# Filler matmuls for TensorE where the recurrence passes from one half-head unit to the next

A Trainium2 kernel in raw Bass, reviewed for correctness before it was run.

## The reference

~~~python
import functools
import jax, jax.numpy as jnp
from jax import lax
import numpy as np
D_MODEL = 1024
BATCH = 1
SEQ = 1024
DEPTH = 1
DEC_BATCH = 8
DEC_SEQ = 4
PAST_LEN = 1024
PAGE_SIZE = 128
N_HEADS = 8
HEAD_DIM = 64
KV_HEADS = 4
ATT_WIDTH = N_HEADS * HEAD_DIM
IDX_HEADS = 8
IDX_DIM = 64
TOPK_MAX = 256
Q_BLOCK = 128
HG_HEADS = 4
HG_KDIM = 128
HG_VDIM = 128
HG_KWIDTH = HG_HEADS * HG_KDIM
HG_VWIDTH = HG_HEADS * HG_VDIM
HG_CHUNK = 64
D_FF = 2816
ROPE_THETA = 10000.0
NORM_EPS = 1e-6
_SEGMENTS = (ATT_WIDTH, KV_HEADS * HEAD_DIM, KV_HEADS * HEAD_DIM,
             IDX_HEADS * IDX_DIM, IDX_DIM, IDX_HEADS,
             HG_KWIDTH, HG_KWIDTH, HG_VWIDTH, HG_VWIDTH,
             D_MODEL, D_MODEL)
IN_COLS = sum(_SEGMENTS)
kernel_name = 'hybrid_dsa_hgrn2_macaron_step'
F32 = jnp.float32
def _split_cols(p):
    out, start = [], 0
    for width in _SEGMENTS:
        out.append(p[..., start:start + width])
        start += width
    return out
def _rms_norm(x, g):
    xf = x.astype(F32)
    y = xf * lax.rsqrt(jnp.mean(xf * xf, axis=-1, keepdims=True) + NORM_EPS)
    return (y * g.astype(F32)).astype(x.dtype)
def _rope(x, pos):
    d = x.shape[-1]
    half = d // 2
    inv = ROPE_THETA ** (-jnp.arange(half, dtype=F32) * 2.0 / d)
    ang = pos.astype(F32)[:, None] * inv[None, :]
    cos = jnp.cos(ang)[None, :, None, :]
    sin = jnp.sin(ang)[None, :, None, :]
    xf = x.astype(F32)
    x1, x2 = xf[..., :half], xf[..., half:]
    return jnp.concatenate([x1 * cos - x2 * sin, x2 * cos + x1 * sin], axis=-1).astype(x.dtype)
def _swiglu(x, w_gate, w_up, w_down):
    return (jax.nn.silu(x @ w_gate) * (x @ w_up)) @ w_down
def _idx_scores(qi, wi, ki):
    s = jnp.einsum('bthd,bsd->bths', qi.astype(F32), ki.astype(F32)) * (IDX_DIM ** -0.5)
    return jnp.einsum('bths,bth->bts', jax.nn.relu(s), wi.astype(F32))
def _gather_rows(rows, idx):
    return jax.vmap(lambda r, i: r[i])(rows, idx)
def _sparse_attend(q, ks, vs, valid):
    b, t, h, d = q.shape
    qg = q.reshape(b, t, KV_HEADS, h // KV_HEADS, d)
    logits = jnp.einsum('btgrd,btkgd->btgrk', qg, ks).astype(F32) * (d ** -0.5)
    logits = jnp.where(valid[:, :, None, None, :], logits, -jnp.inf)
    p = jax.nn.softmax(logits, axis=-1).astype(vs.dtype)
    o = jnp.einsum('btgrk,btkgd->btgrd', p, vs)
    return o.reshape(b, t, h * d).astype(q.dtype)
def _dsa_prompt(q, k, v, qi, ki, wi):
    b, t, h, d = q.shape
    topk = min(TOPK_MAX, t // 4)
    nb = t // Q_BLOCK
    key_pos = jnp.arange(t)
    def blocks(a):
        return a.reshape((b, nb, Q_BLOCK) + a.shape[2:]).swapaxes(0, 1)
    def one_block(args):
        qb, qib, wib, pb = args
        sc = _idx_scores(qib, wib, ki)
        sc = jnp.where(key_pos[None, None, :] <= pb[None, :, None], sc, -jnp.inf)
        _, sel = lax.top_k(sc, topk)
        valid = sel <= pb[None, :, None]
        return _sparse_attend(qb, _gather_rows(k, sel), _gather_rows(v, sel), valid)
    out = lax.map(one_block, (blocks(q), blocks(qi), blocks(wi), key_pos.reshape(nb, Q_BLOCK)))
    return out.swapaxes(0, 1).reshape(b, t, h * d)
def _dsa_sample(q, k, v, qi, ki, wi, *, layer, cache_k, cache_v, cache_ik, page_table):
    db, tn = q.shape[:2]
    n_pages = page_table.shape[1]
    ps = cache_k.shape[2]
    past = n_pages * ps
    total = past + tn
    topk = min(TOPK_MAX, total // 4)
    ki_past = cache_ik[layer, page_table].reshape(db, past, IDX_DIM)
    ki_all = jnp.concatenate([ki_past.astype(ki.dtype), ki], axis=1)
    qpos = past + jnp.arange(tn)
    sc = _idx_scores(qi, wi, ki_all)
    sc = jnp.where(jnp.arange(total)[None, None, :] <= qpos[None, :, None], sc, -jnp.inf)
    _, sel = lax.top_k(sc, topk)
    valid = sel <= qpos[None, :, None]
    from_past = (sel < past)[..., None, None]
    sp = jnp.minimum(sel, past - 1)
    phys = jax.vmap(lambda pt, i: pt[i])(page_table, sp // ps)
    slot = sp % ps
    ns = jnp.clip(sel - past, 0, tn - 1)
    ks = jnp.where(from_past, cache_k[layer, phys, slot].astype(k.dtype), _gather_rows(k, ns))
    vs = jnp.where(from_past, cache_v[layer, phys, slot].astype(v.dtype), _gather_rows(v, ns))
    return _sparse_attend(q, ks, vs, valid)
def _gla_recurrence(q, k, v, logf, s0):
    b, t, h, kd = q.shape
    vd = v.shape[-1]
    c = HG_CHUNK if t % HG_CHUNK == 0 else t
    n = t // c
    def to_chunks(a):
        return a.astype(F32).reshape(b, n, c, h, a.shape[-1]).transpose(1, 0, 3, 2, 4)
    causal = jnp.tril(jnp.ones((c, c), dtype=bool))
    def step(S, inp):
        qc, kc, vc, gc = inp
        G = jnp.cumsum(gc, axis=2)
        o_inter = jnp.einsum('bhtk,bhkv->bhtv', qc * jnp.exp(G), S)
        diff = G[:, :, :, None, :] - G[:, :, None, :, :]
        decay = jnp.exp(jnp.where(causal[:, :, None], diff, -jnp.inf))
        A = jnp.einsum('bhtsk,bhsk->bhts', qc[:, :, :, None, :] * decay, kc)
        o = o_inter + jnp.einsum('bhts,bhsv->bhtv', A, vc)
        G_last = G[:, :, -1:, :]
        S = jnp.exp(G_last[:, :, 0, :])[..., None] * S + jnp.einsum('bhsk,bhsv->bhkv', kc * jnp.exp(G_last - G), vc)
        return S, o
    S, o = lax.scan(step, s0.astype(F32), (to_chunks(q), to_chunks(k), to_chunks(v), to_chunks(logf)))
    o = o.transpose(1, 0, 3, 2, 4).reshape(b, t, h, vd)
    return o, S
def _hgrn2_branch(hq, hf, hi, hg, lb, s0, hg_norm):
    b, t, _ = hq.shape
    q = jax.nn.silu(hq.astype(F32)).reshape(b, t, HG_HEADS, HG_KDIM) * (HG_KDIM ** -0.5)
    z = hf.astype(F32).reshape(b, t, HG_HEADS, HG_KDIM)
    lbh = lb.reshape(HG_HEADS, HG_KDIM)
    f = lbh + (1.0 - lbh) * jax.nn.sigmoid(z)
    k = (1.0 - lbh) * jax.nn.sigmoid(-z)
    v = hi.astype(F32).reshape(b, t, HG_HEADS, HG_VDIM)
    o, S = _gla_recurrence(q, k, v, jnp.log(f), s0)
    o = _rms_norm(o, hg_norm) * jax.nn.silu(hg.astype(F32).reshape(b, t, HG_HEADS, HG_VDIM))
    return o.reshape(b, t, HG_VWIDTH).astype(hq.dtype), S
def _layer(x, pos, attend, s0, lb, ffn1_norm, ffn1_w_gate, ffn1_w_up, ffn1_w_down, mix_norm, w_in,
           q_norm, k_norm, hg_norm, w_branch_attn, w_branch_hgrn, w_out,
           ffn2_norm, ffn2_w_gate, ffn2_w_up, ffn2_w_down):
    b, t, _ = x.shape
    x = x + 0.5 * _swiglu(_rms_norm(x, ffn1_norm), ffn1_w_gate, ffn1_w_up, ffn1_w_down)
    h = _rms_norm(x, mix_norm)
    q, k, v, qi, ki, wi, hq, hf, hi, hg, ga, gr = _split_cols(h @ w_in)
    q = _rope(_rms_norm(q.reshape(b, t, N_HEADS, HEAD_DIM), q_norm), pos)
    k = _rope(_rms_norm(k.reshape(b, t, KV_HEADS, HEAD_DIM), k_norm), pos)
    v = v.reshape(b, t, KV_HEADS, HEAD_DIM)
    qi = _rope(qi.reshape(b, t, IDX_HEADS, IDX_DIM), pos)
    ki = _rope(ki.reshape(b, t, 1, IDX_DIM), pos)[:, :, 0]
    wi = wi * (IDX_HEADS ** -0.5)
    att = attend(q, k, v, qi, ki, wi)
    rec, S = _hgrn2_branch(hq, hf, hi, hg, lb, s0, hg_norm)
    merged = jax.nn.sigmoid(ga) * (att @ w_branch_attn) + jax.nn.sigmoid(gr) * (rec @ w_branch_hgrn)
    x = x + merged @ w_out
    x = x + 0.5 * _swiglu(_rms_norm(x, ffn2_norm), ffn2_w_gate, ffn2_w_up, ffn2_w_down)
    return x, k, v, ki, S
def setup_inputs(seed: int = 0) -> dict:
    key = jax.random.key(seed)
    ks = jax.random.split(key, 26)
    n_pages = PAST_LEN // PAGE_SIZE
    n_used = DEC_BATCH * n_pages
    n_pool = n_used + max(1, n_used // 4)
    def nrm(k, shape, scale):
        return jax.random.normal(k, shape, F32) * scale
    def gain(k, shape):
        return 1.0 + 0.02 * jax.random.normal(k, shape, F32)
    page_table = jax.random.permutation(ks[6], n_pool)[:n_used].reshape(DEC_BATCH, n_pages).astype(jnp.int32)
    return {
        'x_prompt': nrm(ks[0], (BATCH, SEQ, D_MODEL), 1.0),
        'x_sample': nrm(ks[1], (DEC_BATCH, DEC_SEQ, D_MODEL), 1.0),
        'cache_k': nrm(ks[2], (DEPTH, n_pool, PAGE_SIZE, KV_HEADS, HEAD_DIM), 1.0),
        'cache_v': nrm(ks[3], (DEPTH, n_pool, PAGE_SIZE, KV_HEADS, HEAD_DIM), 1.0),
        'cache_idx_k': nrm(ks[4], (DEPTH, n_pool, PAGE_SIZE, IDX_DIM), 1.0),
        'state_hgrn': nrm(ks[5], (DEPTH, DEC_BATCH, HG_HEADS, HG_KDIM, HG_VDIM), 0.5),
        'page_table': page_table,
        'hg_lower_bound': nrm(ks[7], (DEPTH + 1, HG_KWIDTH), 0.1),
        'ffn1_norm': gain(ks[8], (DEPTH, D_MODEL)),
        'ffn1_w_gate': nrm(ks[9], (DEPTH, D_MODEL, D_FF), D_MODEL ** -0.5),
        'ffn1_w_up': nrm(ks[10], (DEPTH, D_MODEL, D_FF), D_MODEL ** -0.5),
        'ffn1_w_down': nrm(ks[11], (DEPTH, D_FF, D_MODEL), D_FF ** -0.5),
        'mix_norm': gain(ks[12], (DEPTH, D_MODEL)),
        'w_in': nrm(ks[13], (DEPTH, D_MODEL, IN_COLS), D_MODEL ** -0.5),
        'q_norm': gain(ks[14], (DEPTH, HEAD_DIM)),
        'k_norm': gain(ks[15], (DEPTH, HEAD_DIM)),
        'hg_norm': gain(ks[16], (DEPTH, HG_VDIM)),
        'w_branch_attn': nrm(ks[17], (DEPTH, ATT_WIDTH, D_MODEL), ATT_WIDTH ** -0.5),
        'w_branch_hgrn': nrm(ks[18], (DEPTH, HG_VWIDTH, D_MODEL), HG_VWIDTH ** -0.5),
        'w_out': nrm(ks[19], (DEPTH, D_MODEL, D_MODEL), D_MODEL ** -0.5),
        'ffn2_norm': gain(ks[20], (DEPTH, D_MODEL)),
        'ffn2_w_gate': nrm(ks[21], (DEPTH, D_MODEL, D_FF), D_MODEL ** -0.5),
        'ffn2_w_up': nrm(ks[22], (DEPTH, D_MODEL, D_FF), D_MODEL ** -0.5),
        'ffn2_w_down': nrm(ks[23], (DEPTH, D_FF, D_MODEL), D_FF ** -0.5),
    }
def reference(x_prompt, x_sample, cache_k, cache_v, cache_idx_k, state_hgrn, page_table, hg_lower_bound,
              ffn1_norm, ffn1_w_gate, ffn1_w_up, ffn1_w_down, mix_norm, w_in, q_norm, k_norm, hg_norm,
              w_branch_attn, w_branch_hgrn, w_out, ffn2_norm, ffn2_w_gate, ffn2_w_up, ffn2_w_down):
    lower_bounds = jnp.cumsum(jax.nn.softmax(hg_lower_bound.astype(F32), axis=0), axis=0)
    b, t = x_prompt.shape[:2]
    db, tn = x_sample.shape[:2]
    past_len = page_table.shape[1] * cache_k.shape[2]
    pos_prompt = jnp.arange(t)
    pos_sample = past_len + jnp.arange(tn)
    s0_prompt = jnp.zeros((b, HG_HEADS, HG_KDIM, HG_VDIM), F32)
    xp, xs = x_prompt, x_sample
    kp_l, vp_l, ikp_l, sp_l, ks_l, vs_l, iks_l, ss_l = [], [], [], [], [], [], [], []
    for l in range(DEPTH):
        w = (ffn1_norm[l], ffn1_w_gate[l], ffn1_w_up[l], ffn1_w_down[l], mix_norm[l], w_in[l],
             q_norm[l], k_norm[l], hg_norm[l], w_branch_attn[l], w_branch_hgrn[l], w_out[l],
             ffn2_norm[l], ffn2_w_gate[l], ffn2_w_up[l], ffn2_w_down[l])
        xp, kp, vp, ikp, sp = _layer(xp, pos_prompt, _dsa_prompt, s0_prompt, lower_bounds[l], *w)
        attend_sample = functools.partial(_dsa_sample, layer=l, cache_k=cache_k, cache_v=cache_v,
                                          cache_ik=cache_idx_k, page_table=page_table)
        xs, ksm, vsm, iksm, ssm = _layer(xs, pos_sample, attend_sample, state_hgrn[l], lower_bounds[l], *w)
        kp_l.append(kp); vp_l.append(vp); ikp_l.append(ikp); sp_l.append(sp.astype(x_prompt.dtype))
        ks_l.append(ksm); vs_l.append(vsm); iks_l.append(iksm); ss_l.append(ssm.astype(state_hgrn.dtype))
    return (xp, xs,
            jnp.stack(kp_l), jnp.stack(vp_l), jnp.stack(ikp_l), jnp.stack(sp_l),
            jnp.stack(ks_l), jnp.stack(vs_l), jnp.stack(iks_l), jnp.stack(ss_l))
_drawn_inputs = setup_inputs
def setup_inputs(seed=0):
    import zlib
    import numpy as np
    out = dict(_drawn_inputs(seed))
    spreads = {}
    factors = {'ffn1_norm': 5.712,
     'mix_norm': 2.728,
     'q_norm': 195.067,
     'k_norm': 27.711,
     'hg_norm': 26.901,
     'ffn2_norm': 29.979,
     'cache_k': 3.312,
     'cache_v': 3.433,
     'cache_idx_k': 3.528}
    for name, (base, spread) in spreads.items():
        noise = np.random.default_rng([zlib.crc32(name.encode()), seed]).standard_normal(out[name].shape)
        drawn = base * np.exp(spread * noise) if base else spread * noise
        out[name] = __import__('jax').numpy.asarray(drawn.astype(out[name].dtype))
    for name, factor in factors.items():
        out[name] = (out[name] * factor).astype(out[name].dtype)
    return out
~~~

## The kernel before

This version passed the check below.

Parts that the change does not touch are left out, as marked.

~~~python
import math
from contextlib import ExitStack
import numpy as np
import concourse.bass as bass
from concourse import mybir
from concourse.bass import DynSlice
F32 = mybir.dt.float32
F32R = mybir.dt.float32r
I32 = mybir.dt.int32
ACT = mybir.ActivationFunctionType
ALU = mybir.AluOpType
AX = mybir.AxisListType
P = 128
D = 1024
KD = D // P
SEQ = 1024
TILES = SEQ // P
TT = TILES + 1
DB, DT = 8, 4
NS = DB * DT
T = SEQ + NS
CH = 352
NCH = T // CH
TP = 1152
CHW = 384
CHUNK = [(0, 384), (384, 384), (768, 288)]
FF = 2816
NFF = FF // P
PAIRS = NFF // 2
EPS = 1e-6
UNIT = 1024
class Scope:
# ... lines 33 to 39 left out
    def __exit__(self, *a):
        self.blocks.close()
        for sem in self.cleared:
            self.nc.release_semaphore(sem)
# ... lines 44 to 46 left out
    def sb(self, name, shape, dt=F32, side=None, align=32):
        return self.stack.enter_context(self.nc.sbuf_tensor(f"{self.tag}_{name}", shape, dt, side=side, align_bytes=align))
    def ps(self, name, shape, dt=F32):
        return self.stack.enter_context(self.nc.psum_tensor(f"{self.tag}_{name}", shape, dt))
    def sem(self, name):
        self.sems.append(self.nc.alloc_semaphore(name=f"{self.tag}_{name}"))
# ... lines 53 to 59 left out
def split_product(nc, out, w_hi, w_lo, x_hi, x_lo, first, last):
    nc.tensor.matmul(out, w_hi, x_hi, start=first, stop=False)
    nc.tensor.matmul(out, w_hi, x_lo, start=False, stop=False)
    return nc.tensor.matmul(out, w_lo, x_hi, start=False, stop=last)
def idle_products(nc, out, ident, count):
    for _ in range(count):
        nc.tensor.matmul(out, ident[:, :], ident[:, :], start=True, stop=True)
RAW = 3
QS = 2 * NCH
OUTS_PER = NCH * KD
LOGS = "natural_log_exp_and_others"
# ... lines 71 to 84 left out
def feed_forward(nc, tag, xT, hhi, hlo, gain, w_gate, w_up, w_down, ident, ones, x_in=None, gain_row=None, next_gain=None,
                 y_out=None, constants=None, x_out=None, given=None, hand=None):
    HALF = KD // 2
    LAST = PAIRS - 1
    E0 = NCH if x_in is not None else 0
    S0 = NCH if x_in is not None else 1
    with Scope(nc, tag) as s:
# ... lines 92 to 586 left out
        def _(pe):
# ... lines 588 to 683 left out
            else:
                for e in range(S0, NCH):
                    sums(e)
                idle_products(nc, gu[:, 1, 1, 0:P], ident, 16)
                for q in range(3):
                    gate_up(0, q)
# ... lines 690 to 726 left out
HD = 64
HEADS, KV = 8, 4
CW = 256
SROW = P - NS
CHUNKS = [("v", 768, 0), ("q", 0, 0), ("hv", 2632, 0), ("q", 256, 2), ("hv", 2888, CW), ("k", 512, 0), ("qi", 1024, 0),
          ("qk", 1280, 2)]
LEAD = 3
PLAIN = [(c, n) for c in (0, 2, 4) for n in range(TT)]
NORMED = [(c, n) for c in (1, 3, 5) for n in range(TT)]
STEPS = PLAIN[:LEAD] + [step for j in range(3 * TT - LEAD) for step in (NORMED[j], PLAIN[j + LEAD])]
STEPS += [step for n in range(LEAD) for step in (NORMED[3 * TT - LEAD + n], (6, n))]
STEPS += [(6, n) for n in range(LEAD, TT)] + [(7, n) for n in range(TT)]
LOAD_AT = {1: 2, 5: 3, 12: 4, 16: 5, 25: 6, 40: 7}
SPLIT_AT = {0: 1, 6: 2, 10: 3, 17: 4, 22: 5, 35: 6, 57: 7}
WS = 4
KI_COLS = HD + HEADS
QK = CW + KI_COLS
# ... lines 744 to 756 left out
def token_projections(nc, hhi, hlo, w_in, q_gain, k_gain, cos, sin, ident, qT_d, kT_d, qiT_d, kiT_d, wi_d, hv_d,
                      k_prompt, k_sample, v_prompt, v_sample, ki_prompt, ki_sample, table, page_table, idx_pages, idx_pages_in,
                      cache_idx_k, hand):
    NC = len(CHUNKS)
    M = NC * TT
    KEEP_LATER = 4
    with Scope(nc, "tok") as s:
# ... lines 764 to 897 left out
        def _(pe):
            def turn(m):
# ... lines 900 to 909 left out
                last.then_inc(turn_done, 1)
            idle_products(nc, proj[:, 3, 0:P], ident, 6)
            for m in range(M):
                c, n = STEPS[m]
# ... lines 914 to 1053 left out
SLABS = TILES - 2 + 1
TOPK = 256
PAGES = 8
PS = 128
PAST = PAGES * PS
SW = PAST + DT
PADB = P + DT
FLOOR = -3.0e38
MASKED = -1.0e30
N_POOL = 80
SLOTS = 4
# ... lines 1065 to 1078 left out
def index_scores(nc, scores, qiT_d, kiT_d, wi_d, pages, pages_in, same_token, new_floor, ident, first, weights):
    with Scope(nc, "idx") as s:
# ... lines 1081 to 1161 left out
        def _(pe):
# ... lines 1163 to 1181 left out
            turn(0)
            idle_products(nc, big[:, 0:P], ident, 12)
            turn(1)
            idle_products(nc, big[:, 0:P], ident, 8)
            pe.wait_ge(wide_lo_done, 1)
            for b in range(DB):
# ... lines 1188 to 1201 left out
                last.then_inc(seq_scored, 1)
            idle_products(nc, turned[:, 0, 0:P], ident, 16)
            pe.wait_ge(sel_in, 16)
            pe.wait_ge(sample_part, 2)
# ... lines 1206 to 1210 left out
            for a, (t, h) in enumerate(steps):
# ... lines 1212 to 1224 left out
                last.then_inc(head_scored, 1)
            idle_products(nc, turned[:, 0, 0:P], ident, 28)
        def split_hi(t):
            nc.scalar.wait_ge(q_in[t % 2], 64 * (t // 2))
# ... lines 1229 to 1308 left out
SECTIONS = [("silu", 1608, 2, 0), ("silu", 3144, 2, 4), ("forget", 2120, 2, 8), ("gate", 3656, 8, 16)]
FEATS = 32
def select_keys_and_project(nc, scores, masks, hhi, hlo, w_in, feat_d, table, pages, pages_in, cache_k, first):
    with Scope(nc, "sel") as s:
# ... lines 1313 to 1334 left out
        def sections(engine, body, peel_last=False):
            for n, (_, _, pairs, _) in enumerate(SECTIONS):
                begin = 0
                end = pairs - 1 if peel_last and n == len(SECTIONS) - 1 else pairs
                if n == 0:
                    body(0, 0, 0, True)
# ... lines 1341 to 1460 left out
def attention(nc, mixed_d, masks, pages, first_pages_in, table, qT_d, kT_d, v_prompt, v_sample, cache_k, cache_v, causal, own,
              ident, values_in):
    SP_PAGES = 5
    PAGE_SHARES = 4
    LAST_SHARE = 16
    with Scope(nc, "att") as s:
# ... lines 1467 to 1515 left out
        PAIR = HEADS // 2
# ... lines 1517 to 1524 left out
        SCALE = HD ** -0.5
# ... lines 1526 to 1624 left out
        def _(pe):
# ... lines 1626 to 1658 left out
            def score(a):
# ... lines 1660 to 1672 left out
                last.then_inc(scored, 1)
            idle_products(nc, turned[:, 0, 0:P], ident, 22)
            pe.wait_ge(s_logits, 2)
            score(0)
# ... lines 1677 to 1748 left out
            def mix_tiles(a, tiles):
                t = tile(steps[a][0])
                n = a % HEADS // 2
                G = n // 2
# ... lines 1753 to 1910 left out
HG = 4
LEVELS = [64, 32, 16, 8, 4, 2, 1]
NL = len(LEVELS) + 1
LATE = NL - 2
UW = SEQ // 2 + NS
def recurrence(nc, mixed_d, feat_d, hv_d, state_in, state_prompt, state_sample, bound, hg_gain, resets, level_masks,
               ident, ones, xT, x_d, x_in, w_raw, load_first):
    RING = 4
    HALF_AT = (0, 4 * HD)
    with Scope(nc, "hg") as s:
        f = s.sb("f", [P, T])
        G = s.sb("G", [P, T])
# ... lines 1923 to 1938 left out
        S = s.sb("S", [P, 2, P])
# ... lines 1940 to 1955 left out
        gain = s.sb("gain", [P, 2])
        pairs = s.ps("pairs", [P, RING, 512])
        o_ps = s.ps("o_ps", [P, 512])
        turned = s.ps("turned", [P, 512])
# ... lines 1960 to 1985 left out
        UNITS = 2 * HG
        CHUNKS_OF = (range(0, TILES // 2), range(TILES // 2, TT))
        COLS = (slice(0, SEQ // 2), slice(SEQ // 2, T))
        WIDTH = (SEQ // 2, T - SEQ // 2)
# ... lines 1990 to 1992 left out
        HALVES = 2 * TILES + 1
# ... lines 1994 to 2036 left out
        LAST = 2 * HG - 1
        ENDS = ((slice(SEQ // 2, SEQ), slice(0, SEQ // 2)), (slice(SEQ, T), slice(SEQ // 2, WIDTH[1])))
# ... lines 2039 to 2124 left out
        def _(pool):
# ... lines 2126 to 2136 left out
            def gated(h, u):
                V = 2 * h + u
# ... lines 2139 to 2160 left out
        def _(act):
# ... lines 2162 to 2165 left out
            def logs(h, u):
                U = 2 * h + u
# ... lines 2168 to 2176 left out
            def total_decay(h, u):
                U = 2 * h + u
# ... lines 2179 to 2184 left out
            def decays(h, u, passes):
                U = 2 * h + u
# ... lines 2187 to 2286 left out
        def _(dve):
# ... lines 2288 to 2306 left out
            def scan(h, u):
                U = 2 * h + u
# ... lines 2309 to 2315 left out
            def distances(h, u, passes):
                U = 2 * h + u
# ... lines 2318 to 2341 left out
            def carried_queries(h, u):
                U = 2 * h + u
# ... lines 2344 to 2348 left out
            def queries(h, u, passes):
                U = 2 * h + u
# ... lines 2351 to 2359 left out
            def mask(h, n):
                w = P if n < TILES else NS
                for i, x in halves_of(n):
# ... lines 2363 to 2368 left out
                    if h == 0 and i == 0:
                        dve.wait_ge(masks_in, 16)
                    to, product = attn[0:w, n % 2 if n < TILES else 2, HALF_AT[x]:], pairs[0:w, i % RING, :]
                    kept = masks[0:w, HALF_AT[x]:]
                    if n < TILES:
# ... lines 2374 to 2390 left out
                                                   st_ps, ALU.mult, ALU.add).then_inc(S_ready, 1)
                else:
                    nc.vector.tensor_copy(S[:, 0, :], st_ps).then_inc(S_ready, 1)
            def decayed_states(h):
                dve.wait_ge(st_loaded, 16 * h + 16)
                wait(dve, new_stored, 16 * h)
                wait(dve, new_ready, h)
                ends = eG[:, SEQ:T].rearrange("p (b j) -> p b j", j=DT)[:, :, DT - 1:DT]
                nc.vector.tensor_tensor(new_st[:, :, :], st[:, :, :], ends.broadcast_to([P, DB, P]), ALU.mult
                                        ).then_inc(new_scaled, 1)
            def new_states(h):
                dve.wait_ge(new_scaled, h + 1)
                dve.wait_ge(new_done, h + 1)
                for x in range(2):
                    st_x = new_st[:, 4 * x:4 * x + 4, :]
                    new = nc.vector.tensor_tensor(st_x, st_x, sum_ps[:, x, :].rearrange("p (a b) -> p a b", b=P), ALU.add)
                new.then_inc(new_ready, 1)
            def variance(h, u):
                V, w = 2 * h + u, WIDTH[u]
                dve.wait_ge(summed, V + 1)
                wait(dve, multiplied, 2 * V)
                if u == 0:
                    v, total = var[:, 0:w], sum_ps[:, 0, 0:w]
                else:
                    v, total = var[:, 0:w].rearrange("p (c t) -> p c t", c=2), sum_ps[:, :, 0:w // 2]
                nc.vector.tensor_scalar(v, total, 1.0 / P, EPS, ALU.mult, ALU.add).then_inc(var_ready, 1)
            def end_variance(x):
                at = ENDS[x][1]
                dve.wait_ge(summed, LAST + x + 1)
                nc.vector.tensor_scalar(var[:, at], pairs[:, 1 + x, 0:at.stop - at.start], 1.0 / P, EPS, ALU.mult, ALU.add
                                        ).then_inc(var_ready, 1)
            def end_norm(x):
                cols, at = ENDS[x]
                dve.wait_ge(rooted, LAST + x + 1)
                nc.vector.tensor_tensor(tmp[:, at], root[:, at], root[:, at], ALU.mult).then_inc(tail_step, 1)
                dve.wait_ge(tail_step, 4 * x + 1)
                nc.vector.tensor_tensor(tmp[:, at], tmp[:, at], var[:, at], ALU.mult).then_inc(tail_step, 1)
                dve.wait_ge(gate_first, x + 1)
                nc.vector.scalar_tensor_tensor(rec[:, cols], rec[:, cols], gain[:, 1:2], root[:, at], ALU.mult, ALU.mult
                                               ).then_inc(tail_step, 1)
                dve.wait_ge(tail_step, 4 * x + 2)
                nc.vector.tensor_scalar(tmp[:, at], tmp[:, at], -0.5, 1.5, ALU.mult, ALU.add).then_inc(tail_step, 1)
                dve.wait_ge(tail_step, 4 * x + 4)
                nc.vector.tensor_tensor(rec[:, cols], rec[:, cols], tmp[:, at], ALU.mult).then_inc(rec_ready, 1)
            def factor(h, u):
                V, w = 2 * h + u, WIDTH[u]
                dve.wait_ge(multiplied, 2 * V + 2)
                nc.vector.tensor_scalar(tmp[:, 0:w], tmp[:, 0:w], -0.5, 1.5, ALU.mult, ALU.add).then_inc(factor_ready, 1)
            def norm(h, u):
                V, w = 2 * h + u, WIDTH[u]
                dve.wait_ge(root_ready, V + 1)
                wait(dve, rec_stored[u], 16 * h)
                dve.wait_ge(gain_ready, 1)
                nc.vector.scalar_tensor_tensor(rec[:, COLS[u]], oT[:, COLS[u]], gain[:, 1:2], root[:, 0:w], ALU.mult,
                                               ALU.mult).then_inc(normed, 1)
            def unit(h, u, after, before, beyond):
                for j, (n, nxt) in enumerate(following(h, u, after)):
                    if n < TILES:
                        state(h, n)
                    else:
                        if not after:
                            end_variance(0)
                        new_states(h)
                    last = n == CHUNKS_OF[u][-1]
                    if after and j == 0:
                        distances(*after, (0, 2, 3))
                    if before and j == 1:
                        variance(*before)
                    if after and j == 1:
                        distances(*after, (5,))
                    if after and j == 2:
                        queries(*after, (2, 3, 4))
                    if before and j == 3:
                        factor(*before)
                    if u == 1 and j == 3:
                        decayed_states(h)
                    if beyond and last:
                        forget(*beyond)
                    if after and j == 3:
                        queries(*after, (6,))
                    if nxt and not last:
                        mask(*nxt)
                    if after and j == 0:
                        distances(*after, (4,))
                    if after and j == 1:
                        distances(*after, (6,))
                        carried_queries(*after)
                    if after and j == 2:
                        queries(*after, (5, 7))
                    if after and j == 3:
                        queries(*after, (1,))
                    if before and j == 3:
                        norm(*before)
                    if nxt and last:
                        mask(*nxt)
                    if beyond and last:
                        scan(*beyond)
            forget(0, 0)
            scan(0, 0)
            distances(0, 0, (0, *range(2, LATE + 1)))
            carried_queries(0, 0)
            queries(0, 0, (*range(2, LATE + 1), LATE + 1, 1))
            forget(0, 1)
            mask(0, 0)
            dve.wait_ge(gain_in, 16)
            nc.vector.tensor_scalar(gain[:, 1:2], gain[:, 0:1], float(P) ** -0.5, None, ALU.mult).then_inc(gain_ready, 1)
            scan(0, 1)
            heads_one_by_one(unit)
            end_norm(0)
            end_variance(1)
            end_norm(1)
        @block.tensor
        def _(pe):
            def pair_products(h, n):
                w = P if n < TILES else NS
                for i, x in halves_of(n):
                    if i < RING:
                        wait(pe, masked, masked_through(h - 1, HALVES - 1))
                    else:
                        pe.wait_ge(masked, masked_through(h, i - RING))
                    for y, lo, c in products_of(n, x):
                        moving = qL[:, y - 1, n * HD:n * HD + c] if y < NL else q[:, tile(n)]
                        last = nc.tensor.matmul(pairs[0:w, i % RING, lo:lo + c], kL[:, min(y - 1, LATE), tile(n)], moving,
                                                start=True, stop=True)
                    last.then_inc(pairs_done, 1)
            def turn(h, n):
                w = P if n < TILES else NS
                wait(pe, kdT_ready, TT * h + n)
                wait(pe, S_ready, TILES * h + n)
                nc.tensor.transpose(kd_ps[0:w, :], kd[:, tile(n)], ident[:, :]).then_inc(kd_turned, 1)
            def states(h, n):
                for u in range(2):
                    if n == CHUNKS_OF[u][0]:
                        pe.wait_ge(hv_loaded[u], 16 * (u + 1) * (h + 1))
                pe.wait_ge(kdT_ready, TT * h + n + 1)
                if n < TILES:
                    wait(pe, S_ready, TILES * h + n)
                    nc.tensor.matmul(st_ps, kdT[:, n % 2, :], hv[:, n, :], start=True, stop=True
                                     ).then_inc(st_done, 1)
                else:
                    pe.wait_ge(var_ready, 2 * h + 1)
                    pe.wait_ge(own_in, 16 * DB)
                    for x in range(2):
                        last = nc.tensor.matmul(sum_ps[:, x, :], kdT[:, n % 2, :],
                                                own_v[:, h, 4 * x:4 * x + 4, :].rearrange("p a b -> p (a b)"),
                                                start=True, stop=True)
                    last.then_inc(new_done, 1)
            def outputs(h, n, nxt):
                w = P if n < TILES else NS
                o, kept = o_ps[:, 0:w], attn[:, n % 2 if n < TILES else 2, :]
                wait(pe, o_kept, TT * h + n)
                carried = 0 < n < TILES
                if carried:
                    pe.wait_ge(S_ready, TILES * h + n)
                    nc.tensor.matmul(o, S[:, (n + 1) % 2, :], q_in[:, tile(n)], start=True, stop=False)
                order = halves_of(n) if carried else halves_of(n)[::-1]
                for i, x in order:
                    if nxt and (i, x) == order[-1]:
                        turn(*nxt)
                    pe.wait_ge(masked, masked_through(h, i))
                    for y, lo, c in products_of(n, x)[::1 if carried else -1]:
                        part = kept[:, HALF_AT[x] + lo:HALF_AT[x] + lo + c]
                        if y == NL:
                            last = nc.tensor.matmul(o, hv[:, n, :], part, start=not carried, stop=carried)
                        else:
                            last = nc.tensor.matmul(half(o, y, 1), hv[:, n, :], blocks(part, y), start=False, stop=(n == 0 and y == 1))
                if n == TILES:
                    pe.wait_ge(st_loaded, 16 * h + 16)
                    for b in range(DB):
                        if b % 2 == 0:
                            idle_products(nc, pairs[:, 3, 0:P], ident, 3)
                        last = nc.tensor.matmul(o[:, DT * b:DT * (b + 1)], st[:, b, :],
                                                q_in[:, SEQ + DT * b:SEQ + DT * (b + 1)], start=False, stop=(b == DB - 1))
                last.then_inc(o_done, 1)
            def sums(h, u):
                V, w = 2 * h + u, WIDTH[u]
                pe.wait_ge(squared, V + 1)
                wait(pe, var_ready, V)
                if u == 1:
                    pe.wait_ge(new_ready, h + 1)
                for x in range(u + 1):
                    c = w // (u + 1)
                    last = nc.tensor.matmul(sum_ps[:, x, 0:c], ones[:, :], sq[:, x * c:(x + 1) * c], start=True, stop=True)
                last.then_inc(summed, 1)
            def end_sums(x):
                at = ENDS[x][1]
                pe.wait_ge(squared, LAST + x + 1)
                nc.tensor.matmul(pairs[:, 1 + x, 0:at.stop - at.start], ones[:, :], sq[:, at], start=True, stop=True
                                 ).then_inc(summed, 1)
            def ready(h, u):
                if h == u == 0:
                    pe.wait_ge(zeroed, 1)
                pe.wait_ge(qL_ready, (NL - 1) * (2 * h + u + 1))
            def unit(h, u, after, before, beyond):
                for n, nxt in following(h, u, after):
                    last = n == CHUNKS_OF[u][-1]
                    if nxt and not last:
                        pair_products(*nxt)
                    outputs(h, n, None if last else nxt)
                    if nxt and last:
                        ready(*after)
                        pair_products(*nxt)
                        turn(*nxt)
                    if nxt:
                        states(*nxt)
                    if not after and n >= TILES - 1:
                        end_sums(n - TILES + 1)
                    if before and n == CHUNKS_OF[u][0]:
                        sums(*before)
                    elif n == 0:
                        for x in range(2):
                            nc.tensor.matmul(sum_ps[:, x, :], ident[:, :], kL[:, LATE, COLS[0]], start=True, stop=True)
            idle_products(nc, sum_ps[:, 0, 0:P], ident, 48)
            for n in range(1, NL - 1):
                pe.wait_ge(qL_ready, n)
                idle_products(nc, sum_ps[:, 0, 0:P], ident, 3)
            ready(0, 0)
            turn(0, 0)
            pair_products(0, 0)
            states(0, 0)
            heads_one_by_one(unit)
            idle_products(nc, turned[:, 0:P], ident, 24)
def load_branch_weights(engine, w_attn, w_hgrn, raw, w_loaded, n, u):
    wa = w_attn.rearrange("(G g r d) n -> g d G r n", G=2, g=2, r=2)
    wr = w_hgrn.rearrange("(k p) n -> p k n", p=P)
    halves = raw[:, u, :].rearrange("p (m k f) -> p m k f", m=2, k=4)
    for g in range(2):
        for G in range(2):
            engine.dma_start(halves[g * HD:(g + 1) * HD, 0, 2 * G:2 * G + 2, :], wa[g][:, G, :, DynSlice(n * P, P)]
                             ).then_inc(w_loaded[u], 16)
    engine.dma_start(halves[:, 1, :, :], wr[:, :, DynSlice(n * P, P)]).then_inc(w_loaded[u], 16)
def merge(nc, xT, x_in, mixed_d, feat_d, w_attn, w_hgrn, w_out, raw, w_loaded, ident, ones, end, w_gate, w_up, end_gain):
    RING = 3
    with Scope(nc, "merge") as s:
        bhi = end.branches[:, 0:8 * T].rearrange("p (a b) -> p a b", b=T)
        blo = end.branches[:, 8 * T:16 * T].rearrange("p (a b) -> p a b", b=T)
        square_sums = end.square_sums
        mhi = s.sb("mhi", [P, KD, T], F32R)
        mlo = s.sb("mlo", [P, KD, T], F32R)
        whi = s.sb("whi", [P, 2, UNIT], F32R)
        wlo = s.sb("wlo", [P, 2, UNIT], F32R)
        branch = s.sb("branch", [P, RING, 2, CH])
        gates_room = s.sb("gates", [P, 3, CH])
        both = square_sums[:, 0:2 * CH].rearrange("p (a b) -> p a b", a=2)
        gates = [[gates_room[:, 0, :], gates_room[:, 1, :]], [gates_room[:, 2, :], square_sums[:, 2 * CH:3 * CH]]]
        SQUARES = 2 * RING
        squares = branch[:, :, :, :].rearrange("p a b c -> p (a b) c")
        end_raw = gates_room[:, :, :].rearrange("p a b -> p (a b)")[:, 0:UNIT]
        var = square_sums[:, 0:CHW]
        free = branch[:, :, :, :].rearrange("p a b c -> p (a b c)")
        root, tmp = free[:, 0:CHW], free[:, 2 * CH:2 * CH + CHW]
        ps = s.ps("ps", [P, 2, 2, 512])
        out_ps = s.ps("out_ps", [P, 4, 512])
        branch_in = [s.sem(f"branch_in{n}") for n in range(RING)]
        gates_in = [s.sem(f"gates_in{n}") for n in range(2)]
        b_hi_done, b_lo_done = s.sem("b_hi_done"), s.sem("b_lo_done")
        w_hi_done, w_lo_done = s.sem("w_hi_done"), s.sem("w_lo_done")
        mult_done = s.sem("mult_done")
        ps_done, gated, summed, m_hi_done, m_lo_done = (s.sem("ps_done"), s.sem("gated"), s.sem("summed"),
                                                        s.sem("m_hi_done"), s.sem("m_lo_done"))
        out_done, out_added = s.sem("out_done"), s.sem("out_added")
        squared, gathered, last_gathered = s.sem("squared"), s.sem("gathered"), s.sem("last_gathered")
        var_summed, var_ready, logged, rooted, refined = (s.sem("var_summed"), s.sem("var_ready"), s.sem("logged"),
                                                          s.sem("rooted"), s.sem("refined"))
        block = s.block()
        parts = [(c, j) for c in range(NCH) for j in range(4)]
        def part_of(x, c, j):
            return x[:, 2 * j:2 * j + 2, c * CH:(c + 1) * CH]
        wo = w_out.rearrange("(k p) n -> p k n", p=P)
        def pairs(engine, body):
            body(0, 0, 0, True)
            with engine.Fori(1, 4) as i:
                body(0, i, i, False)
            with engine.Fori(0, 4) as i:
                body(1, i, i + 4, False)
        @block.sync
        def _(sp):
            def load_part(n):
                c, j = parts[n]
                if n >= RING:
                    sp.wait_ge(b_lo_done, n - RING + 1)
                sp.dma_start(branch[:, n % RING, :, :], part_of(mixed_d.rearrange("b p t -> p b t"), c, j)
                             ).then_inc(branch_in[n % RING], 16)
            def load_gates(i, y, first=False):
                u, c = y // 3, y % 3
                if not first:
                    sp.wait_ge(gated, 12 * i + 2 * y - 2)
                for m in range(2):
                    sp.dma_start(gates[y % 2][m],
                                 feat_d[DynSlice(16 + 8 * m + 2 * i + u, 1)][:, :, c * CH:(c + 1) * CH
                                                                             ].rearrange("a p t -> (a p) t")
                                 ).then_inc(gates_in[y % 2], 16)
            for n in range(8):
                load_part(n)
            load_gates(0, 0, True)
            load_gates(0, 1, True)
            for n in range(8, 12):
                load_part(n)
            for y in range(2, 6):
                load_gates(0, y)
            with sp.Fori(1, 4) as i:
                for y in range(6):
                    load_gates(i, y)
            sp.wait_ge(ps_done, 24)
            sp.wait_ge(gated, 48)
            sp.dma_start(end.gain[:, :], end_gain).then_inc(end.gain_in, 16)
            for u in range(4):
                if u:
                    sp.wait_ge(end.w_lo_done, u)
                sp.dma_start(end_raw.rearrange("p (k f) -> p k f", k=KD), gate_or_up(w_gate, w_up, 0, u)).then_inc(end.loaded, 16)
        @block.gpsimd
        def _(pool):
            s.clear_retired(pool)
            def body(kind, i, pair, first):
                for u in range(2):
                    if first:
                        continue
                    pool.wait_ge(w_lo_done, 2 * pair + u - 1)
                    if kind == 0:
                        load_branch_weights(pool, w_attn, w_hgrn, raw, w_loaded, 2 * i + u, u)
                    else:
                        pool.dma_start(raw[:, u, :].rearrange("p (k f) -> p k f", k=KD), wo[:, :, (2 * i + u) * P:(2 * i + u + 1) * P]
                                       ).then_inc(w_loaded[u], 16)
                        if 2 * i + u >= 5:
                            gather(2 * i + u - 4)
            def gather(m):
                for c in range(NCH):
                    n = NCH * (m - 1) + c
                    acc = square_sums[:, c * CH:(c + 1) * CH]
                    pool.wait_ge(squared, n + NCH + 1)
                    if n >= NCH:
                        pool.wait_ge(gathered, n - NCH + 1)
                    nc.gpsimd.tensor_tensor(acc, acc, squares[:, n % SQUARES, :], ALU.add).then_inc(gathered, 1)
            body(0, 0, 0, True)
            with pool.Fori(1, 4) as i:
                body(0, i, i, False)
            for i in range(4):
                body(1, i, i + 4, False)
            gather(4)
            gather(5)
        @block.scalar
        def _(act):
            def hi(u):
                nc.scalar.activation(whi[:, u, :], raw[:, u, :], ACT.Copy).then_inc(w_hi_done, 1)
            def square(m):
                for c in range(NCH):
                    n = NCH * (m - 1) + c
                    act.wait_ge(out_added, n + NCH + 1)
                    if n >= SQUARES:
                        act.wait_ge(gathered, n - SQUARES + 1)
                    dst = squares[:, n % SQUARES, :] if m else square_sums[:, c * CH:(c + 1) * CH]
                    nc.scalar.activation(dst, xT[:, m, c * CH:(c + 1) * CH], ACT.Square).then_inc(squared, 1)
            def last_square(n):
                act.wait_ge(out_added, 18 + n + 1)
                act.wait_ge(gathered, 15)
                nc.scalar.activation(squares[:, n, :], xT[:, KD - 2 + n % 2, n // 2 * CH:(n // 2 + 1) * CH], ACT.Square
                                     ).then_inc(squared, 1)
            def end_hi(u):
                act.wait_ge(end.loaded, 16 * u + 16)
                nc.scalar.activation(end.whi[:, u, :], end_raw, ACT.Copy).then_inc(end.w_hi_done, 1)
            for n, (c, j) in enumerate(parts):
                act.wait_ge(branch_in[n % RING], 16 * (n // RING) + 16)
                nc.scalar.activation(part_of(bhi, c, j), branch[:, n % RING, :, :], ACT.Copy).then_inc(b_hi_done, 1)
                if n in (0, 5):
                    act.wait_ge(w_loaded[n // 5], 80)
                    hi(n // 5)
            with act.Fori(1, 4) as i:
                for u in range(2):
                    act.wait_ge(w_loaded[u], 80 * i + 80)
                    act.wait_ge(ps_done, 6 * i + 3 * u - 3)
                    hi(u)
            for u in range(2):
                act.wait_ge(w_loaded[u], 16 + 320)
                act.wait_ge(ps_done, 24 - 3 * (1 - u))
                hi(u)
            for i in range(1, 4):
                for u in range(2):
                    act.wait_ge(w_loaded[u], 16 * i + 16 + 320)
                    act.wait_ge(out_done, 6 * i + 3 * u - 3)
                    hi(u)
                    square(2 * i + u - 2)
                    if 2 <= 2 * i + u - 1 < 6:
                        end_hi(2 * i + u - 3)
            for n in range(5):
                last_square(n)
            act.wait_ge(var_ready, 1)
            act.wait_ge(last_gathered, 4)
            nc.scalar.activation(root, var, ACT.Ln).then_inc(logged, 1)
            act.wait_ge(logged, 1)
            nc.scalar.activation(root, root, ACT.Exp, scale=-0.5).then_inc(rooted, 1)
            last_square(5)
        @block.vector
        def _(dve):
            def lo(u, pair):
                dve.wait_ge(w_hi_done, 2 * pair + u + 1)
                nc.vector.tensor_tensor(wlo[:, u, :], raw[:, u, :], whi[:, u, :], ALU.subtract).then_inc(w_lo_done, 1)
            def gate(i, u, c, first):
                y = 3 * u + c
                e = 6 * i + y
                dve.wait_ge(ps_done, e + 1)
                dve.wait_ge(gates_in[y % 2], 32 * (3 * i + y // 2) + 32)
                for m in range(2):
                    g = gates[y % 2][m]
                    nc.vector.tensor_tensor(g, g, ps[:, y % 2, m, 0:CH], ALU.mult).then_inc(mult_done, 1)
# ... lines 2795 to 2879 left out
        def _(pe):
            def body(kind, i, pair, first):
                for u in range(2):
                    pe.wait_ge(w_lo_done, 2 * pair + u + 1)
                    for c in range(NCH):
# ... lines 2885 to 2897 left out
                        else:
# ... lines 2899 to 2906 left out
                            last.then_inc(out_done, 1)
            idle_products(nc, out_ps[:, 3, 0:P], ident, 14)
            body(0, 0, 0, True)
            with pe.Fori(1, 4) as i:
# ... lines 2911 to 2927 left out
OUTS = [("y_prompt", (1, SEQ, D)), ("y_sample", (DB, DT, D)), ("k_prompt", (1, 1, SEQ, KV, HD)), ("v_prompt", (1, 1, SEQ, KV, HD)),
        ("idx_k_prompt", (1, 1, SEQ, HD)), ("hgrn_prompt", (1, 1, HG, P, P)), ("k_sample", (1, DB, DT, KV, HD)),
        ("v_sample", (1, DB, DT, KV, HD)), ("idx_k_sample", (1, DB, DT, HD)), ("hgrn_sample", (1, DB, HG, P, P))]
def build(nc, a, o):
    scratch = {name: nc.dram_tensor(f"scratch_{name}", shape, F32).ap()
# ... lines 2933 to 3002 left out
GAINS = ('mix_norm', 'ffn2_norm')
def shape_tables():
    half = HD // 2
    inv = (10000.0 ** (-np.arange(half) * 2.0 / HD)).astype(np.float32)
    pos = np.concatenate([np.arange(SEQ), np.zeros(P - NS), SEQ + np.tile(np.arange(DT), DB)]).astype(np.float32)
# ... lines 3008 to 3025 left out
def kernel(**inputs):
# ... lines 3027 to 3042 left out
    for name, v in arrays.items():
        a[name[3:]] = nc.dram_tensor(name, v.shape, mybir.dt.from_np(v.dtype), kind="ExternalInput").ap()
    o = {}
    for name, shape in OUTS:
        o[name] = nc.dram_tensor(f"out_{name}", shape, F32, kind="ExternalOutput").ap()
# ... lines 3048 to 3051 left out
~~~

## The change

Between two units of the recurrence, TensorE waits first for the next unit's scaled queries and then for the copy of the transposed keys. The change fills both waits with three dummy identity products each, so that the array stays busy and its clock is not throttled during the stall. The results go to the last ring slot of `pairs`, which holds nothing live at that point and which the decode outputs already use for the same purpose.

~~~diff
--- before.py
+++ after.py
@@ -2587,11 +2587,13 @@
                     if nxt and not last:
                         pair_products(*nxt)
                     outputs(h, n, None if last else nxt)
                     if nxt and last:
+                        idle_products(nc, pairs[:, 3, 0:P], ident, 3)
                         ready(*after)
                         pair_products(*nxt)
                         turn(*nxt)
+                        idle_products(nc, pairs[:, 3, 0:P], ident, 3)
                     if nxt:
                         states(*nxt)
                     if not after and n >= TILES - 1:
                         end_sums(n - TILES + 1)
~~~

## The check

The check is the build for the chip, then a run in the instruction-level simulator with its race detector on. The run must end, and the outputs must be finite and agree with the reference within bounds. The ways it can end:

A. it passes
B. a data race: two accesses to the same memory (SBUF, PSUM or DRAM) that nothing orders, a PSUM bank conflict among them
C. a semaphore race: a wait that different increments can meet, or an increment or clear that is not ordered with a wait and can change what the wait sees
D. deadlock or hang: instructions wait on each other for ever, whether the build finds the cycle, the simulator stops, or the run times out
E. NaN or inf turns up in an output or on the way
F. wrong values: finite, but they differ from the reference by more than the check allows
G. a read of memory that was never written or still holds another tile's data, or an access out of bounds
H. the build refuses the kernel: no space, an operand or instruction that the hardware rules do not allow, or a check of the builder such as low-precision accumulation
I. the chip stops the program with an error

## The review, before the run

The change adds two calls `idle_products(nc, pairs[:, 3, 0:P], ident, 3)` under `if nxt and last`. They carry no wait and no increment. The questions are therefore who else uses bank 3 of `pairs` at those points, and whether anything live is overwritten.

**Who uses slot 3.** `pair_products` writes `pairs[0:w, i % RING, ...]` with `RING = 4`. `HALVES = 2 * TILES + 1` is 17. `halves_of` is not shown, but this count fits halves 2n and 2n+1 for a full tile and the single half 16 for the sample chunk. Even tiles then use slots 0 and 1, odd tiles use 2 and 3, and chunk 8 uses slot 0. The visible reader is the DVE `mask`, through `product = pairs[0:w, i % RING, :]`. It counts its progress in `masked`.

**First call, end of u = 0 (n = 3).** Slot 3 last held half 7. `outputs(h, 3)` visits every half of the tile and executes `pe.wait_ge(masked, masked_through(h, i))`, half 7 included, before it consumes the masked copy from `attn`. These waits precede the dummies in PE program order. The DVE read of bank 3 is thus finished and ordered, and the next `mask` on DVE is for tile 4, in banks 0 and 1.

**First call, end of u = 1 (n = 8).** Slot 3 last held half 15, and `outputs(h, 7)` waited for its mask. The old code already writes this same region inside `outputs(h, 8)`, where `b % 2 == 0`. The new call follows it directly with nothing between that touches slot 3.

**Second call.** It comes after `pair_products(*nxt)`, which is the doubtful place: a dummy product must not overwrite a fresh pair product.
- After n = 3, `nxt` is tile 4: halves 8 and 9, slots 0 and 1.
- After n = 8, `nxt` is tile 0 of the next head: halves 0 and 1, slots 0 and 1.

Neither reaches slot 3. The next real writer is tile 5 (halves 10 and 11) or tile 1 (halves 2 and 3). It runs later on the same in-order engine and writes with `start=True`, so no dummy value survives under the columns that `products_of` names.

**Accumulation bits.** A `start=True` product clears the written-bits of its whole 2 KiB bank in the quadrants it writes, as the Trainium skill's PSUM page states. No group is open in bank 3, because all pair products use `start=True, stop=True`. The accumulating `o` group is in `o_ps` and has closed before the first call.

**Other banks.** `turn` writes `kd_ps`, whose copy may run during the second call. The definitions of `kd_ps`, `st_ps` and `sum_ps` are not shown. Four banks of `pairs`, one of `o_ps`, one of `turned` and two for `sum_ps` make exactly eight. The `S_ready` wait in `turn` fits `kd_ps` and `st_ps` sharing `turned`. An alias into slot 3 would also sit badly with the existing dummies there.

**The tail.** `end_sums` uses `pairs[:, 1 + x, ...]`, slots 1 and 2, and only where `not after`. With no following unit, `nxt` should be empty at the last chunk, so the new calls should not be issued there.

**Semaphores and deadlock.** No count changes: `pairs_done`, `kd_turned`, `masked` and the rest keep their numbers. The dummies wait for nothing and delay PE by a bounded time. Those of the second call come between `kd_turned` and the wait on `kdT_ready`, which another engine satisfies independently.

**Operands.** The output is 128 fp32 columns in one bank. `ident` is used the same way throughout the function and is loaded long before. The call is textually the one that already passed the build.

**Numerics.** Nothing reads the dummy results, so the values are unchanged.

The second call deserves the least trust, since its safety rests on the first chunk of every unit being even-numbered. `CHUNKS_OF` starts at 0 and at 4, so that holds.

Chances: A 95%, B 2%, C 0.5%, D 0.5%, E 0.25%, F 1%, G 0.25%, H 0.25%, I 0.25%.

Forecast: A.

## The result

The version passed the check. It also gave the right result on a Trainium2 chip.

## An earlier try

An earlier version of this change failed with a data race:

~~~text
PsumBankConflict: PSUM bank conflict (core 0): PE WRITE(hg_turned) and the earlier DVE READ(hg_turned) both use PSUM bank 5, partitions 0-31, and nothing orders them: the earlier instruction is DVE instruction #1843 and engine PE is only synchronized with DVE instructions through #1840. Two engines may not access one 2048-byte PSUM bank within the same 32-partition quadrant at the same time, reads included and whether or not their bytes overlap (here partitions 0-127 on DVE and 0-127 on PE): the bank is one single-ported RAM per partition and the hardware does not arbitrate. On trn2 the NEFF runs to completion and NRT reports TRAINIUM_NC_ERROR_TYPE_PSUM_COLLISION (NRT_EXEC_COMPLETED_WITH_ERR, code 1004), a colliding read can return corrupted data and a colliding Activation or DVE write is mostly dropped; measured for every pairing of a PE write, an Activation read or write and a DVE read or write in one block, clean across quadrants and across banks. Order the two with a semaphore wait, or put them on different banks. (neuron-cc's scheduler fences such pairs, in a pass concourse does not run; Tile serializes the accesses to each PSUM bank.)
[cut]
~~~

From that version to this one:

~~~diff
--- before.py
+++ after.py
@@ -2582,23 +2582,23 @@
                     pe.wait_ge(zeroed, 1)
                 pe.wait_ge(qL_ready, (NL - 1) * (2 * h + u + 1))
             def unit(h, u, after, before, beyond):
                 for n, nxt in following(h, u, after):
                     last = n == CHUNKS_OF[u][-1]
                     if nxt and not last:
                         pair_products(*nxt)
                     outputs(h, n, None if last else nxt)
                     if nxt and last:
-                        idle_products(nc, turned[:, 2 * P:3 * P], ident, 3)
+                        idle_products(nc, pairs[:, 3, 0:P], ident, 3)
                         ready(*after)
                         pair_products(*nxt)
                         turn(*nxt)
-                        idle_products(nc, turned[:, 2 * P:3 * P], ident, 3)
+                        idle_products(nc, pairs[:, 3, 0:P], ident, 3)
                     if nxt:
                         states(*nxt)
                     if not after and n >= TILES - 1:
                         end_sums(n - TILES + 1)
                     if before and n == CHUNKS_OF[u][0]:
                         sums(*before)
                     elif n == 0:
                         for x in range(2):
                             nc.tensor.matmul(sum_ps[:, x, :], ident[:, :], kL[:, LATE, COLS[0]], start=True, stop=True)
~~~

## Which parts matter

Each of these was run through the same check:

- the change without its part at lines 2591 to 2591 (from `ready(*after)`) of the kernel before: passed the check
- the change without its part at lines 2594 to 2594 (from `if nxt:`) of the kernel before: passed the check

## Why

The two calls are safe because bank `pairs[:, 3, ...]` has no live data and no open reader at either place. The earlier try shows that the choice of bank decides it. It made the same two calls at the same two places, into `turned[:, 2 * P:3 * P]`, and ended in a `PsumBankConflict` between a PE write and a DVE read of `hg_turned`. The passing version differs only in the target.

**Why `turned` was not free.** `turned` is 512 fp32 per partition, one whole bank. Disjoint columns therefore do not help; the message says so ("whether or not their bytes overlap"). PE was synchronized with DVE through #1840, and the reader was #1843.

Two places may fit, if `st_ps` and `kd_ps` both lie in `turned`; their definitions are not shown.
- At the first call after chunk 3, `outputs(h, 3)` has waited for `S_ready` at `TILES * h + 3`. The DVE read of `st_ps` for chunk 3 raises it to `TILES * h + 4`. PE first waits for that value in the later `turn`, through `wait(pe, S_ready, TILES * h + n)` with n = 4.
- At the second call, `turn` has just written `kd_ps`. PE waits for its copy only in `states`, through `pe.wait_ge(kdT_ready, TT * h + n + 1)`. The engine of that copy is not shown, and this place fits only if it is DVE.

The message does not say which call was the PE write.

**First call, slot 3.** With `RING = 4` and halves 2n and 2n+1 per full tile, slot 3 last held half 7 (after chunk 3) or half 15 (after chunk 8). `outputs` runs `pe.wait_ge(masked, masked_through(h, i))` for each half, so that mask read is over before PE reaches the dummies. After chunk 8, `outputs` has itself already written dummies there, where `b % 2 == 0`. A call placed ahead of `outputs(h, n, ...)` would have lost this wait for half 7 and could have met the DVE read (not run).

**Second call, slot 3.** `pair_products(*nxt)` has just filled the slots of tile 4 or of the next head's tile 0: halves 8 and 9, or 0 and 1, so slots 0 and 1. Dummies in slot 0 or 1 would overwrite fresh products or meet the mask's read of them (not run). The same would happen in slot 3 if a unit began on an odd tile (not run). `CHUNKS_OF` starts at 0 and at `TILES // 2`, which is 4, both even.

**Later users of slot 3.** The next real products there come from tile 5 or tile 1. They are issued later by the same engine with `start=True, stop=True`, so no dummy value survives in the columns they write. No accumulation group is open in the bank; the group of `outputs` lies in `o_ps`.

**Counts.** The dummies neither wait nor increment, so every semaphore keeps its number.

**The partial runs.** Leaving out either call still passes. Neither call therefore depends on the other for correctness.

**Not settled.** `following`, `halves_of`, `masked_through` and the body of `mask` are left out, so the half numbering and the emptiness of `nxt` at the tail are inferred. The pass agrees with them. No timing is shown, so whether the dummies help is open.

## On a chip

The version also gave the right result on a Trainium2 chip, so correctness was confirmed there for that run. Still open is the speed: the Trainium skill's TensorE page says the array's clock drops back after an idle window of about 3.4 µs, but no measurement of these waits, or of the dummies' effect on them, is shown.

## The review in hindsight

The forecast was right. The deciding step was to number the halves at both boundaries: slots 0 and 1 for the fresh products, slot 3 last held by half 7 or 15, and each of those masks already waited for inside `outputs`.

The review also noticed that `turn` writes `kd_ps`, "whose copy may run during the second call", and that the `S_ready` wait in `turn` fits `kd_ps` and `st_ps` sharing `turned`. The earlier try confirms that DVE reads `turned` with no order against PE at one of the two places; it does not say whether that read is of `kd_ps` or of `st_ps`. It also puts `turned` in bank 5, which agrees with the review's budget of four banks for `pairs`, then `o_ps`, then `turned`.

One argument was thin. That an alias into slot 3 "would also sit badly with the existing dummies" covers only the places where dummies already stood, not the two new ones. The `S_ready` wait in `turn`, named in the same paragraph, was the stronger ground.

## What to carry to other kernels

When filler matmuls are added, treat each one as a real write to its whole PSUM bank. Find the last access (read or write) to that bank by each other engine, and the wait that TensorE has already executed for it at that exact point in program order. Unused columns of a bank that another engine is reading are no refuge, as the message of the earlier try says. In a ring, work out by number which slots the products just before the filler have filled.
